# A change to a kernel

A Trainium2 kernel in raw Bass for eight cores. Each change is traced through the code before it is run; then its result is given, and at the end why.

## The inputs

From the reference program:

~~~python
D_MODEL = 1024
BATCH = 8
SEQ = 2048
DEPTH = 1
D_CONV = D_MODEL // 2
CONV_WIDTH = 3
N_HEADS = 8
N_KV_HEADS = 2
HEAD_DIM = 64
D_ATTN = N_HEADS * HEAD_DIM
IDX_HEADS = 8
IDX_DIM = 64
TOPK_MAX = 256
Q_BLOCK = 128
N_BRANCH = 2
D_FF = 4 * D_MODEL
LN_EPS = 1e-5
ALPHA = (2 * DEPTH) ** 0.25
BETA = (8 * DEPTH) ** -0.25
IN_SIZES = (D_CONV, D_CONV, D_CONV,
            N_HEADS * HEAD_DIM, N_KV_HEADS * HEAD_DIM, N_KV_HEADS * HEAD_DIM,
            IDX_HEADS * IDX_DIM, IDX_DIM, IDX_HEADS,
            N_BRANCH * D_MODEL)
D_IN = sum(IN_SIZES)
def setup_inputs(seed: int = 0) -> dict:
    key = jax.random.key(seed)
    ks = jax.random.split(key, 16)
    f32 = jnp.float32
    nrm = lambda k, shape, scale: jax.random.normal(k, shape, f32) * scale
    x = jax.random.normal(ks[0], (BATCH, SEQ, D_MODEL), f32)
    w_in = nrm(ks[1], (DEPTH, D_MODEL, D_IN), D_MODEL ** -0.5)
    conv_w = nrm(ks[2], (DEPTH, CONV_WIDTH, D_CONV), CONV_WIDTH ** -0.5)
    idx_k_norm_g = 1.0 + nrm(ks[3], (DEPTH, IDX_DIM), 0.02)
    idx_k_norm_b = nrm(ks[4], (DEPTH, IDX_DIM), 0.02)
    w_branch = nrm(ks[5], (DEPTH, N_BRANCH, D_CONV, D_MODEL), BETA * D_CONV ** -0.5)
    w_o = nrm(ks[6], (DEPTH, D_MODEL, D_MODEL), BETA * D_MODEL ** -0.5)
    ln1_g = 1.0 + nrm(ks[7], (DEPTH, D_MODEL), 0.02)
    ln1_b = nrm(ks[8], (DEPTH, D_MODEL), 0.02)
    w_up = nrm(ks[9], (DEPTH, D_MODEL, D_FF), BETA * D_MODEL ** -0.5)
    w_down = nrm(ks[10], (DEPTH, D_FF, D_MODEL), BETA * D_FF ** -0.5)
    ln2_g = 1.0 + nrm(ks[11], (DEPTH, D_MODEL), 0.02)
    ln2_b = nrm(ks[12], (DEPTH, D_MODEL), 0.02)
    return {"x": x, "w_in": w_in, "conv_w": conv_w,
            "idx_k_norm_g": idx_k_norm_g, "idx_k_norm_b": idx_k_norm_b,
            "w_branch": w_branch, "w_o": w_o, "ln1_g": ln1_g, "ln1_b": ln1_b,
            "w_up": w_up, "w_down": w_down, "ln2_g": ln2_g, "ln2_b": ln2_b}
~~~

## The kernel

This version passes the check below. Parts that the changes do not touch are left out, as marked.

~~~python
import numpy as np
import ml_dtypes
import concourse.bass as bass
import concourse.mybir as mybir
from concourse.bass_utils import run_bass_kernel_spmd
F32 = mybir.dt.float32
BF16 = mybir.dt.bfloat16
ALU = mybir.AluOpType
AF = mybir.ActivationFunctionType
AX = mybir.AxisListType
S = 2048
D = 1024
NT = S // 128
NCH = D // 128
D_IN = 4936
DFF = 4096
NF = DFF // 128
ALPHA = 2.0 ** 0.25
LN_EPS = 1e-5
TOPK = 256
NIT = 10
NEG = -1.0e30
MASKNEG = -30000.0
PAIRS = 7
RELUS = 8
C_B, C_C, C_U, C_Q, C_K, C_V, C_QI, C_KI, C_WI, C_GA, C_GB = 0, 512, 1024, 1536, 2048, 2176, 2304, 2816, 2880, 2888, 3912
KB = 1024
class Signal:
    def __init__(self, nc, name, counts):
        self.title = name
        self.sem = nc.alloc_semaphore(name)
        self.count = 0
        self.known = name in counts
        self.counts = counts.setdefault(name, {})
    def on(self, event, by=1):
        self.count += by
        self.counts[event] = self.count
        return self.sem, by
    def name(self, event):
        self.counts[event] = self.count
    def at(self, event):
        if self.known and event not in self.counts and min([x for x in event if isinstance(x, int)], default=0) >= 0:
            raise KeyError((self.title, event))
        return self.sem, self.counts.get(event, 0)
    def all(self, events):
        return self.sem, max(self.at(e)[1] for e in events)
    def now(self):
        return self.sem, self.count
class Engine:
    def __init__(self, eng):
        self.eng = eng
        self.passed = {}
    def wait_ge(self, sem, count):
        if count > self.passed.get(sem.num, 0):
            self.passed[sem.num] = count
            self.eng.wait_ge(sem, count)
class Bank:
    def __init__(self, psum, number, before):
        self.f32 = psum[:, number * 512:(number + 1) * 512]
        self.bf16 = self.f32.bitcast(BF16)
        self.number = number
        self.before = before
        self.freed = []
    def free(self, signal, event):
        self.freed.append((signal.title, event))
class Banks:
    def __init__(self, nc, released, planned):
        self.psum = nc.alloc_psum_tensor("psum", [128, 4096], F32)
        self.planned = planned
        self.groups = {}
        self.latest = {}
        self.released = released
    def take(self, group):
        b = self.planned[group]
        before = self.latest.get(b)
        self.latest[b] = group
        self.groups[group] = Bank(self.psum, b, self.released.get(before, ()))
        return self.groups[group]
    def of(self, group):
        return self.groups[group]
def ix_cols(i, kc):
    return min(512, 128 * (i + 1) - kc * 512)
def at_cols(m, j):
    return 512 * (m + 1) - max(512 * m, 128 * j)
def n_kc(i):
    return (128 * (i + 1) + 511) // 512
IX = [(i, kc, h) for i in range(2, NT) for kc in range(n_kc(i)) for h in range(8)]
IX_AT = {x: n for n, x in enumerate(IX)}
AT = [(m, hp, j) for m in range(4) for hp in range(4) for j in range(4 * m + 4)]
AT_AT = {x: n for n, x in enumerate(AT)}
def at_all(kind, ms):
    return [(kind, m, hp, j) for m in ms for hp in range(4) for j in range(4 * m + 4)]
def ixa_all(m):
    return [("ixa",) + x for x in IX if x[0] // 4 == m]
def merge_all(kinds, ms=range(4)):
    return [(kind, dc, m) for kind in kinds for m in ms for dc in range(NCH)]
def ym_all():
    return [("ym", m, hp) for m in range(4) for hp in range(4)]
def proj_all():
    return [(kind, j, 3) for kind in ("qi", "q") for j in range(4)] + [("k", 3), ("v", 3)]
def before(table, n, back):
    return table[n - back] if n >= back else (n - back,)
def proj_units(m):
    tiles = range(4 * m, 4 * m + 4)
    units = [("x", t) for t in tiles]
    if m < 3:
        units += [("xl", t + 4) for t in tiles]
    units += [("ki", m)] + [("qi", j, m) for j in range(4)] + [("kn", m), ("kit", m)]
    return units + [("q", j, m) for j in range(4)] + [("k", m), ("v", m)]
def index_units(p):
    units = []
    for i in (2 * p, 2 * p + 1):
        units.append(("dw", i))
        for kc in range(n_kc(i)):
            units += [("ixa", i, kc, h) for h in range(8)] + [("ixb", i, kc, h) for h in range(8)] + [("ixe", i, kc)]
        units.append(("range", i))
    return units
def bisect_units(p):
    units = []
    for it in range(NIT):
        units += [("bis", 2 * p, it), ("bis", 2 * p + 1, it)]
    for i in (2 * p, 2 * p + 1):
        units += [("mask", i)] + [("mk", i, j0) for j0 in range(0, i + 1, 8)]
    return units
def attention_units(m):
    units = []
    for hp in range(4):
        for j in range(4 * m + 4):
            units += [("sc", m, hp, j), ("pv", m, hp, j)]
        units += [("nrm", m, hp, 0), ("nrm", m, hp, 1), ("rcp", m, hp), ("ym", m, hp)]
    return units
def conv_units():
    units = [("cw", 0), ("cw", 1)]
    for j in range(4):
        for m in range(4):
            units += [("cc", j, m), ("cu", j, m), ("cb", j, m)]
        if j < 2:
            units.append(("cw", j + 2))
    return units
def merge_units(m):
    units = [("ya", m)]
    for dc in range(NCH):
        units += [("ga", dc, m), ("gb", dc, m), ("pp", dc, m)]
    return units
def norm_units(tiles):
    units = []
    for t in tiles:
        units += [("wo", t), ("ln", t), ("lh", t), ("nb", t), ("hT", t)]
        if t + 3 < NT:
            units.append(("xr", t + 3))
    return units
# ... lines 152 to 174 left out
    def __init__(self, engine, unit, us, after, take, frees, lag):
        self.engine, self.unit, self.us, self.after = engine, unit, us, after
        self.take, self.frees, self.lag = take, frees, lag
def mm(n):
    return n / 2400 + 0.004
def act_us(n):
    return 0.17 + n / 1200
def dve_us(n):
    return 0.16 + n / 960
def evict_us(n, packed=1):
    return act_us(n), 0.16 + n / (960 * packed)
def parts_of(u):
    kind = u[0]
    out = []
    def all_on(engine, units):
        return [(engine, x) for x in units]
    def part(engine, us, after=(), take=(), frees=(), lag=0.0):
        out.append(Part(engine, u, us, [a for a in after if min([x for x in a[1] if isinstance(x, int)], default=0) >= 0], take, frees, lag))
    if kind == "const":
# ... lines 194 to 211 left out
    elif kind in ("qi", "q", "k", "v"):
        m = u[-1]
        part("pe", 8 * mm(512), [("any", ("x", 4 * m + t)) for t in range(4)] + [("pool", ("xl", 3)) if kind == "qi" else ("pool", ("load", "w_q"))], take=[u])
        after = [("pe", u)]
# ... lines 216 to 221 left out
        part("any", (0.8, 1.0) if kind == "v" else evict_us(512), after, frees=[u])
    elif u == ("load", "w_q"):
        part("pool", 10.0, lag=6.0)
    elif kind == "dw":
        i = u[1]
        part("pool", 1.92, [("dve", ("ki", i // 4)), ("pe", ("ixb", i - 2, n_kc(i - 2) - 1, 7) if i >= 4 else ("ixb", -1))])
    elif kind == "ixa":
        _, i, kc, h = u
        n, m = ix_cols(i, kc), i // 4
        part("pe", mm(n), [("any", ("kit", kc)), ("any", ("qi", h // 2, m))], take=[u])
        part("any", evict_us(n), [("pe", u), ("pe", ("ixb",) + before(IX, IX_AT[i, kc, h], RELUS))], frees=[u])
    elif kind == "ixb":
        _, i, kc, h = u
        after = [("any", ("ixa", i, kc, h)), ("pool", ("dw", i))]
        if h > 0:
            after.append(("pe", ("ixb", i, kc, h - 1)))
        part("pe", mm(ix_cols(i, kc)), after, take=[("sacc", i, kc)] if h == 0 else [])
    elif kind == "ixe":
        _, i, kc = u
        after = [("pe", ("ixb", i, kc, 7))]
# ... lines 242 to 250 left out
        _, i, it = u
        n = 128 * (i + 1)
        after = [("pool", ("bis", i, it - 1)), ("dve", ("range", i))]
# ... lines 254 to 258 left out
        part("dve", 0.3 + 0.6 * 0.128 * (u[1] + 1), [("pool", ("bis", u[1], NIT - 1))])
    elif kind == "mk":
        _, i, j0 = u
        m, nb = i // 4, min(8, i + 1 - j0)
        part("pe", nb * 0.06, [("dve", ("mask", i))], take=[u])
        part("any", evict_us(128 * nb, 2), [("pe", u)] + (all_on("pe", at_all("sc", [m - 2])) if m > 1 else []), frees=[u])
    elif kind == "sc":
        _, m, hp, j = u
        n = at_cols(m, j)
        after = [("any", ("q", hp, m)), ("any", ("k", j // 4)), ("dve", ("const",))]
        for i in range(max(2, 4 * m), 4 * m + 4):
            after += [("any", ("mk", i, j0)) for j0 in range(0, i + 1, 8)]
        part("pe", 4 * mm(n), after, take=[u + (0,), u + (1,)])
        part("act", 2 * act_us(n), [("pe", u), ("pe", ("pv",) + before(AT, AT_AT[m, hp, j], 4))], frees=[u + (0,), u + (1,)])
    elif kind == "pv":
        _, m, hp, j = u
        after = [("act", ("sc", m, hp, j)), ("any", ("v", j // 4))]
        if j > 0:
            after.append(("pe", ("pv", m, hp, j - 1)))
        part("pe", 2 * mm(at_cols(m, j)), after, take=[("acc", m, hp, 0), ("acc", m, hp, 1)] if j == 0 else [])
    elif kind == "nrm":
        _, m, hp, g = u
        n = 4 * m + hp
        after = [("pe", ("pv", m, hp, 4 * m + 3)), ("sp", ("nrm", (n - 2) // 4, (n - 2) % 4, g)), ("dve", ("ym", (n - 2) // 4, (n - 2) % 4))]
        part("any", evict_us(512), after, frees=[("acc", m, hp, g)])
        part("sp", 0.1, [("any", u), ("dve", ("rcp", (n - 2) // 4, (n - 2) % 4))], lag=2.2)
# ... lines 285 to 292 left out
    elif kind in ("cc", "cu", "cb"):
# ... lines 294 to 301 left out
            part("act", 0.72, [("dve", u), ("dve", ("cb",) + last)])
        else:
            part("dve", 2.2, [("pe", u), ("act", ("cu", j, m)), ("sp", ("cb", (n - 2) // 4, (n - 2) % 4))], frees=[u])
            part("sp", 0.1, [("dve", u)], lag=2.5)
    elif u == ("load", "w_g"):
        part("pool", 3.6, all_on("dve", [("mask", i) for i in range(2, NT)]), lag=22.0)
    elif u == ("load", "w_p"):
        part("pool", 2.7, [("pool", ("load", "w_g"))] + [("pe", ("mk", i, j0)) for i in (14, 15) for j0 in (0, 8)] + [("pe", ("ixb", 15, 3, 7))], lag=14.0)
    elif u == ("load", "w_o"):
        part("pool", 2.0, all_on("pe", at_all("sc", [3])), lag=14.0)
        part("sp", 0.2, all_on("pe", at_all("pv", [3])), lag=5.0)
    elif kind == "ya":
        m = u[1]
        part("sp", 0.1, [("sp", ("cb", j, x)) for j in range(4) for x in range(m + 1)] + all_on("pe", merge_all(["pp"], [m - 2]) if m > 1 else ixa_all(2) + ixa_all(3)), lag=3.5)
    elif kind in ("ga", "gb"):
        dc, m = u[1:]
        n = 8 * m + dc
        part("pe", 8 * mm(512), [("pool", ("load", "w_g"))], take=[u])
        part("act", act_us(512), [("pe", u), ("dve", ("pp", (n - 2) % 8, (n - 2) // 8) if n > 1 else ("pp", -1)), ("pe", ("ixb", 15, 3, 7))], frees=[u])
# ... lines 321 to 324 left out
        after = [("pe", u), ("act", ("ga", dc, m)), ("act", ("gb", dc, m)), ("pool", ("pp", (n - 2) % 8, (n - 2) // 8) if n > 1 else ("pp", -1))]
# ... lines 326 to 358 left out
        _, g, f = u
# ... lines 360 to 367 left out
        _, g, t = u
# ... lines 369 to 381 left out
URGENT = ("bis", "mask", "mk", "range", "ixe", "nrm", "rcp", "ym", "dw")
EARLY = ("const", "xl", "x", "ki", "kn", "kit", "qi", "q", "k", "v", "ixa", "ixb", "sc", "pv", "cc", "cu", "cb", "mk")
def banks_for(group):
    kind = group[0]
    if kind == "acc":
        return (6, 7)
    if kind == "sacc":
        return (5,)
    if kind in ("wo", "hT", "up", "down") or (kind in ("ga", "gb", "pp") and group[2] > 0):
        return tuple(range(8))
    return tuple(range(5))
# ... lines 393 to 472 left out
    def choose(groups, bank_free, now):
        taken = []
        for g in groups:
            usable = [b for b in banks_for(g) if bank_free[b] <= now and b not in taken]
            if not usable:
                return None
            taken.append(min(usable, key=lambda b: bank_free[b]))
        return taken
class Ctx:
    pass
def declare(nc, counts, released, plan):
# ... lines 484 to 486 left out
    def din(name, shape, dt=F32):
        return nc.dram_tensor(name, list(shape), dt, kind="ExternalInput").ap()
# ... lines 489 to 505 left out
    k.out_d = nc.dram_tensor("out", [S, D], F32, kind="ExternalOutput").ap()
    k.h_scr = nc.dram_tensor("h_scr", [S, D], F32, kind="Internal").ap()
    k.y_scr = nc.dram_tensor("y_scr", [128, 4, S], BF16, kind="Internal").ap()
    k.r_scr = nc.dram_tensor("r_scr", [2, 2, 512], F32, kind="Internal").ap()
# ... lines 510 to 514 left out
    nc.alloc_sbuf_tensor("slab", [128, int(nc.sbuf_usable_end) - base - 64], mybir.dt.uint8)
    def at(offset, name, shape, dt):
        t = nc.alloc_sbuf_tensor_at(name, [128] + list(shape), dt, offset=base + int(offset))
        return t[tuple(slice(None) for _ in range(len(shape) + 1))]
    k.ident = at(0, "ident", [128], BF16)
# ... lines 520 to 527 left out
    k.sm = [[at(2304 + 256 * (2 * i + e), "tk%d%d" % (i, e), [64], F32) for e in range(2)] for i in range(2)]
# ... lines 529 to 538 left out
    k.kT = at(58 * KB, "kT", [S], BF16)
    k.V = [at((62 + 4 * g) * KB, "V%d" % g, [NT, 128], BF16) for g in range(2)]
    k.y_bT = [at((70 + 4 * m) * KB, "y_bT%d" % m, [4, 512], BF16) for m in range(4)]
    k.maskT = [at((86 + 12 * i) * KB, "maskT%d" % i, [12 + 4 * i, 512], BF16) for i in range(2)]
    k.score = [at((114 + 8 * i) * KB, "score%d" % i, [S], F32) for i in range(4)]
    k.xb = [at((114 + 8 * i + 6) * KB, "xb%d" % i, [D], BF16) for i in range(4)]
    k.junk = [at((146 + 4 * e) * KB, "junk%d" % e, [S], BF16) for e in range(2)]
    k.rtmp = [at((154 + i) * KB, "rtmp%d" % i, [512], BF16) for i in range(8)]
    k.dw = [at((162 + 2 * i) * KB, "dw%d" % i, [8, 128], BF16) for i in range(2)]
    k.ptile = [at((166 + i) * KB, "pt%d" % i, [512], BF16) for i in range(8)]
    k.yt = [[at((174 + 4 * i + 2 * g) * KB, "yt%d%d" % (i, g), [512], F32) for g in range(2)] for i in range(2)]
    k.rcb = [at((182 + 2 * i) * KB, "rcb%d" % i, [512], F32) for i in range(2)]
    k.w_qi = at(186 * KB, "w_qi", [NCH, 512], BF16)
    k.w_q = at(194 * KB, "w_q", [NCH, 512], BF16)
    k.w_k = at(202 * KB, "w_k", [NCH, 128], BF16)
    k.w_v = at(204 * KB, "w_v", [NCH, 128], BF16)
    k.w_kw = at(206 * KB, "w_kw", [NCH, 72], BF16)
    k.w_cv = [[at((186 + 6 * i + 2 * s) * KB, "w_cv%d%d" % (i, s), [NCH, 128], BF16) for s in range(3)] for i in range(2)]
    k.c_sb = at(198 * KB, "c_sb", [512], F32)
# ... lines 558 to 577 left out
    k.ps = Banks(nc, released, plan.bank)
    k.signals = {}
    def signal(name):
        k.signals[name] = Signal(nc, name, counts)
        return k.signals[name]
# ... lines 583 to 601 left out
    def by(unit):
        return k.dve_done if plan.who.get(unit) == "dve" else k.act_done
    k.by = by
    return k
def pe_program(k, units):
    nc, ps, by = k.nc, k.ps, k.by
    pe = Engine(nc.tensor)
    done, act, dve, pool = k.pe_done, k.act_done, k.dve_done, k.pool_done
    def bank(group):
        b = ps.take(group)
        for signal, event in b.before:
            pe.wait_ge(*k.signals[signal].at(event))
        return b
    def project(group, p, w, x, rows, n=NCH):
        for c in range(n):
            i = nc.tensor.matmul(p, w(c), x[:, c, rows], start=(c == 0), stop=(c == n - 1))
        i.then_inc(*done.on(group))
    for u in units:
        kind = u[0]
# ... lines 621 to 646 left out
        elif kind in ("qi", "q", "k"):
# ... lines 648 to 650 left out
            for t in range(4 * m, 4 * m + 4):
                pe.wait_ge(*by(("x", t)).at(("x", t)))
            if kind == "k":
                project(u, b.f32, lambda c: k.w_k[:, c, :], k.xT, slice(m * 512, (m + 1) * 512))
# ... lines 655 to 657 left out
        elif kind == "v":
# ... lines 659 to 661 left out
            for t in range(4 * m, 4 * m + 4):
                pe.wait_ge(*by(("x", t)).at(("x", t)))
                for c in range(NCH):
                    i = nc.tensor.matmul(b.f32[:, (t % 4) * 128:(t % 4 + 1) * 128], k.xT[:, c, t * 128:(t + 1) * 128], k.w_v[:, c, :],
                                         start=(c == 0), stop=(c == NCH - 1))
            i.then_inc(*done.on(u))
        elif kind == "ixa":
            _, i_, kc, h = u
            n, m, e2 = ix_cols(i_, kc), i_ // 4, h % 2
            b = bank(u)
            pe.wait_ge(*by(("kit", kc)).at(("kit", kc)))
            pe.wait_ge(*by(("qi", h // 2, m)).at(("qi", h // 2, m)))
            nc.tensor.matmul(b.f32[:, 0:n], k.qiT[m % 2][64 * e2:64 * e2 + 64, h // 2, (i_ % 4) * 128:(i_ % 4 + 1) * 128],
                             k.kiT2[64 * e2:64 * e2 + 64, kc * 512:kc * 512 + n], start=True, stop=True).then_inc(*done.on(u))
        elif kind == "ixb":
            _, i_, kc, h = u
# ... lines 678 to 681 left out
            pe.wait_ge(*pool.at(("dw", i_)))
            pe.wait_ge(*by(a).at(a))
            nc.tensor.matmul(ps.of(("sacc", i_, kc)).f32[:, 0:n], k.dw[i_ % 2][:, h, :], k.rtmp[IX_AT[i_, kc, h] % RELUS][:, 0:n],
                             start=(h == 0), stop=(h == 7)).then_inc(*done.on(u))
# ... lines 686 to 693 left out
        elif kind == "sc":
            _, m, hp, j = u
            n = at_cols(m, j)
            c0 = 512 - n
            banks = [bank(u + (g,)) for g in range(2)]
            pe.wait_ge(*by(("q", hp, m)).at(("q", hp, m)))
            pe.wait_ge(*by(("k", j // 4)).at(("k", j // 4)))
            for g in range(2):
                nc.tensor.matmul(banks[g].f32[:, 0:n], k.kT[64 * g:64 * g + 64, j * 128:(j + 1) * 128], k.qT[m][64 * g:64 * g + 64, hp, c0:512],
                                 start=True, stop=False)
            for i_ in range(max(2, 4 * m), 4 * m + 4):
                for j0 in range(0, i_ + 1, 8):
                    pe.wait_ge(*by(("mk", i_, j0)).at(("mk", i_, j0)))
            if m == 0:
                pe.wait_ge(*dve.at(("mask0",)))
            for g in range(2):
                nc.tensor.matmul(banks[g].f32[:, 0:n], k.ident, k.maskT[m % 2][:, j, c0:512], start=False, stop=True).then_inc(*done.on(u + (g,)))
            done.name(u)
        elif kind == "pv":
            _, m, hp, j = u
            n = at_cols(m, j)
            if j == 0:
                for g in range(2):
                    bank(("acc", m, hp, g))
            pe.wait_ge(*by(("v", j // 4)).at(("v", j // 4)))
            for g in range(2):
                pe.wait_ge(*act.at(("exp", m, hp, j, g)))
                nc.tensor.matmul(ps.of(("acc", m, hp, g)).f32[:, 512 - n:512], k.V[g][:, j, :], k.ptile[2 * (AT_AT[m, hp, j] % 4) + g][:, 0:n],
                                 start=(j == 0), stop=(j == 4 * m + 3)).then_inc(*done.on(u + (g,)))
            done.name(u)
        elif kind in ("cc", "cu", "cb"):
            j, m = u[1:]
            b = bank(u)
            w = k.w_cv[j % 2][("cc", "cu", "cb").index(kind)]
            pe.wait_ge(*k.cv_in[j % 2].at(("in", j)))
            project(u, b.f32, lambda c: w[:, c, :], k.xT, slice(m * 512, (m + 1) * 512))
        elif kind in ("ga", "gb"):
# ... lines 731 to 765 left out
        elif kind == "up":
# ... lines 767 to 770 left out
            for t in range(4 * g, 4 * g + 4):
                pe.wait_ge(*by(("hT", t)).at(("hT", t)))
            project(u, b.f32, lambda c: k.wup[n % 4][:, c, (f % 4) * 128:(f % 4 + 1) * 128], k.hT[g], slice(0, 512))
        elif kind == "down":
# ... lines 775 to 784 left out
def act_program(k, units):
    nc, ps, by = k.nc, k.ps, k.by
    act = Engine(nc.scalar)
    done, pe, dve, pool = k.act_done, k.pe_done, k.dve_done, k.pool_done
    for u in units:
        kind = u[0]
# ... lines 791 to 800 left out
        elif kind in ("qi", "q"):
# ... lines 802 to 805 left out
            elif kind == "q" and m == 3:
                act.wait_ge(*pe.all(at_all("sc", [0])))
            nc.scalar.copy(out=(k.qiT[m % 2] if kind == "qi" else k.qT[m])[:, j, :], in_=ps.of(u).f32).then_inc(*done.on(u))
            ps.of(u).free(done, u)
        elif kind == "k":
# ... lines 811 to 822 left out
        elif kind == "ixa":
            _, i_, kc, h = u
            n, r = ix_cols(i_, kc), IX_AT[i_, kc, h]
            act.wait_ge(*pe.at(u))
            act.wait_ge(*pe.at(("ixb",) + before(IX, r, RELUS)))
            nc.scalar.activation(out=k.rtmp[r % RELUS][:, 0:n], in_=ps.of(u).f32[:, 0:n], func=AF.Relu).then_inc(*done.on(u))
            ps.of(u).free(done, u)
        elif kind == "bis":
# ... lines 831 to 834 left out
            if it == 0:
                act.wait_ge(*dve.at(("tab", i_)))
                if i_ > 3:
                    act.wait_ge(*pe.all([("mk", i_ - 2, j0) for j0 in range(0, i_ - 1, 8)]))
            else:
                act.wait_ge(*pool.at(("mid", i_, it - 1)))
            act.wait_ge(*done.now())
            nc.scalar.activation(out=k.junk[0][:, 0:n], in_=k.score[2 * (p % 2)][:, 0:n], func=AF.Sign, bias=sm[:, 8:9], scale=1.0,
                                 accum_out=sm[:, 36 + it:37 + it]).then_inc(*done.on(("cnt", i_, it)))
        elif kind == "mk":
            _, i_, j0 = u
            m, off, nb = i_ // 4, i_ % 4 * 128, min(8, i_ + 1 - j0)
            act.wait_ge(*pe.at(u))
            if m > 1:
                act.wait_ge(*pe.all(at_all("sc", [m - 2])))
            nc.scalar.copy(out=k.maskT[m % 2][:, j0:j0 + nb, off:off + 128],
                           in_=ps.of(u).bf16[:, 0:nb * 128].rearrange("p (j t) -> p j t", j=nb)).then_inc(*done.on(u))
            ps.of(u).free(done, u)
        elif kind == "sc":
            _, m, hp, j = u
            n, a = at_cols(m, j), AT_AT[m, hp, j]
            for g in range(2):
                act.wait_ge(*pe.at(u + (g,)))
                act.wait_ge(*pe.at(("pv",) + before(AT, a, 4) + (g,)))
                nc.scalar.activation(out=k.ptile[2 * (a % 4) + g][:, 0:n], in_=ps.of(u + (g,)).f32[:, 0:n], func=AF.Exp, scale=0.125).then_inc(*done.on(("exp", m, hp, j, g)))
                ps.of(u + (g,)).free(done, ("exp", m, hp, j, g))
        elif kind == "nrm":
            _, m, hp, g = u
            n = 4 * m + hp
            b = ps.of(("acc", m, hp, g))
            act.wait_ge(*pe.at(("pv", m, hp, 4 * m + 3, g)))
            act.wait_ge(*dve.at(("ym", (n - 2) // 4, (n - 2) % 4)))
            act.wait_ge(*k.dens_in[n % 2][g].at(("in", n - 2)))
            nc.scalar.copy(out=k.yt[n % 2][g], in_=b.f32).then_inc(*done.on(u))
# ... lines 869 to 876 left out
        elif kind == "cu":
# ... lines 878 to 880 left out
            act.wait_ge(*dve.at(("cb", (n - 1) // 4, (n - 1) % 4)))
            nc.scalar.activation(out=k.cacc, in_=k.vpad[:, 2:514], func=AF.Identity, scale=k.convw[:, j * 3 + 2:j * 3 + 3]).then_inc(*done.on(("tap", j, m)))
        elif kind in ("ga", "gb"):
            dc, m = u[1:]
# ... lines 885 to 888 left out
            if n < 2:
                act.wait_ge(*pe.at(("ixb", 15, 3, 7)))
            nc.scalar.activation(out=k.sg[s][n % 2], in_=ps.of(u).f32, func=AF.Tanh, scale=0.5).then_inc(*done.on(u))
            ps.of(u).free(done, u)
        elif kind == "ln":
# ... lines 894 to 898 left out
            act.wait_ge(*dve.all(ym_all()))
            nc.scalar.activation(out=k.nn[t % 3], in_=k.xr[t % 3], func=AF.Identity, bias=mv[:, 4:5], scale=mv[:, 2:3]).then_inc(*done.on(u))
        elif kind == "nb":
            t = u[1]
# ... lines 903 to 931 left out
def dve_program(k, units):
    nc, ps, by = k.nc, k.ps, k.by
    v = Engine(nc.vector)
    done, pe, act, pool = k.dve_done, k.pe_done, k.act_done, k.pool_done
    def stats(r, st, mv, name, t, before):
        for q in range(2):
            v.wait_ge(*done.at(("res" + name, t, q)))
            nc.vector.bn_stats(out=st[:, q * 6:(q + 1) * 6], in_=r[:, q * 512:(q + 1) * 512]).then_inc(*done.on(("st" + name, t)))
        v.wait_ge(*done.now())
        v.wait_ge(*act.at(before))
        nc.vector.bn_aggr(out=mv[:, 0:2], in_=st[:, 0:12]).then_inc(*done.on(("var" + name, t)))
    def scaled_mean(mv, name, t):
        v.wait_ge(*pool.at(("rstd" + name, t)))
        nc.vector.scalar_tensor_tensor(out=mv[:, 4:5], in0=mv[:, 0:1], scalar=-1.0, in1=mv[:, 2:3], op0=ALU.mult,
                                       op1=ALU.mult).then_inc(*done.on(("nmr" + name, t)))
    def residual(t, name, alpha, banks, loaded):
        r = k.xr[t % 3]
        for half in range(2):
            b = ps.of(banks + (half,))
            v.wait_ge(*pe.at(banks + (half,)))
            v.wait_ge(*loaded)
            nc.vector.scalar_tensor_tensor(out=r[:, half * 512:(half + 1) * 512], in0=r[:, half * 512:(half + 1) * 512], scalar=alpha,
                                           in1=b.f32, op0=ALU.mult, op1=ALU.add).then_inc(*done.on(("res" + name, t, half)))
            b.free(done, ("res" + name, t, half))
    for u in units:
        kind = u[0]
# ... lines 958 to 963 left out
                nc.vector.tensor_copy(out=k.maskT[0][:, j, 128 * j:128 * j + 128], in_=k.triT).then_inc(*done.on(("mask0",)))
# ... lines 965 to 1001 left out
        elif kind in ("qi", "q"):
# ... lines 1003 to 1008 left out
            nc.vector.tensor_copy(out=(k.qiT[m % 2] if kind == "qi" else k.qT[m])[:, j, :], in_=ps.of(u).f32).then_inc(*done.on(u))
# ... lines 1010 to 1030 left out
        elif kind == "ixe":
# ... lines 1032 to 1046 left out
            if nd > 0:
                nc.vector.tensor_scalar(out=sc[:, 0:nd], in0=b.f32[:, 0:nd], scalar1=0.0, scalar2=NEG, op0=ALU.add, op1=ALU.max,
                                        accum_out=sm[:, kc:kc + 1]).then_inc(*done.on(u))
            if nd < n:
                nc.vector.tensor_tensor(out=sc[:, nd:n], in0=b.f32[:, nd:n], in1=k.negtri, op=ALU.add).then_inc(*done.on(u))
            b.free(done, u)
        elif kind == "range":
# ... lines 1054 to 1058 left out
            for kc in range(n_kc(i_)):
                v.wait_ge(*done.at(("ixe", i_, kc)))
            nc.vector.tensor_reduce(out=sm[:, parts:parts + 1], in_=sc[:, 128 * i_:128 * i_ + 128], axis=AX.X, op=ALU.max).then_inc(*done.on(("top", i_)))
            nc.vector.tensor_reduce(out=sm[:, 6:7], in_=sc[:, 0:TOPK], axis=AX.X, op=ALU.min).then_inc(*done.on(("lo", i_)))
            v.wait_ge(*done.now())
            nc.vector.tensor_reduce(out=sm[:, 5:6], in_=sm[:, 0:parts + 1], axis=AX.X, op=ALU.max).then_inc(*done.on(("hi", i_)))
            v.wait_ge(*done.now())
            nc.vector.tensor_tensor(out=sm[:, 7:8], in0=sm[:, 5:6], in1=sm[:, 6:7], op=ALU.subtract).then_inc(*done.on(("R", i_)))
            v.wait_ge(*done.now())
            nc.vector.tensor_scalar(out=sm[:, 16:36], in0=k.pow2, scalar1=sm[:, 7:8], scalar2=None, op0=ALU.mult).then_inc(*done.on(("tab", i_)))
            nc.vector.scalar_tensor_tensor(out=sm[:, 8:9], in0=sm[:, 7:8], scalar=0.5 if e else -0.5, in1=sm[:, 6:7], op0=ALU.mult,
                                           op1=ALU.add if e else ALU.subtract).then_inc(*done.on(("tab", i_)))
        elif kind == "bis":
# ... lines 1072 to 1075 left out
            if it == 0:
                v.wait_ge(*done.at(("tab", i_)))
                if i_ > 3:
                    v.wait_ge(*pe.all([("mk", i_ - 2, j0) for j0 in range(0, i_ - 1, 8)]))
            else:
                v.wait_ge(*pool.at(("mid", i_, it - 1)))
                v.wait_ge(*done.at(("cnt", i_, it - 1)))
            nc.vector.tensor_scalar(out=k.junk[1][:, 0:n], in0=k.score[2 * (p % 2) + 1][:, 0:n], scalar1=sm[:, 8:9], scalar2=0.0,
                                    op0=ALU.is_ge, op1=ALU.add, accum_out=sm[:, 36 + it:37 + it]).then_inc(*done.on(("cnt", i_, it)))
        elif kind == "mask":
            i_ = u[1]
            p, e = i_ // 2, i_ % 2
            n = 128 * (i_ + 1)
            v.wait_ge(*pool.at(("tau", i_)))
            if e == 0:
                v.wait_ge(*act.at(("cnt", i_, NIT - 1)))
            else:
                v.wait_ge(*done.at(("cnt", i_, NIT - 1)))
            nc.vector.tensor_scalar(out=k.junk[e][:, 0:n], in0=k.score[2 * (p % 2) + e][:, 0:n], scalar1=k.sm[p % 2][e][:, 10:11], scalar2=MASKNEG,
                                    op0=ALU.is_lt, op1=ALU.mult).then_inc(*done.on(u))
        elif kind == "mk":
            _, i_, j0 = u
            m, off, nb = i_ // 4, i_ % 4 * 128, min(8, i_ + 1 - j0)
            v.wait_ge(*pe.at(u))
            if m > 1:
                v.wait_ge(*pe.all(at_all("sc", [m - 2])))
            nc.vector.tensor_copy(out=k.maskT[m % 2][:, j0:j0 + nb, off:off + 128],
                                  in_=ps.of(u).bf16[:, 0:nb * 128].rearrange("p (j t) -> p j t", j=nb)).then_inc(*done.on(u))
            ps.of(u).free(done, u)
        elif kind == "nrm":
            _, m, hp, g = u
            n = 4 * m + hp
            b = ps.of(("acc", m, hp, g))
            v.wait_ge(*pe.at(("pv", m, hp, 4 * m + 3, g)))
            v.wait_ge(*done.at(("ym", (n - 2) // 4, (n - 2) % 4)))
            v.wait_ge(*k.dens_in[n % 2][g].at(("in", n - 2)))
# ... lines 1112 to 1119 left out
        elif kind == "ym":
# ... lines 1121 to 1123 left out
            for g in range(2):
                half, a = slice(64 * g, 64 * g + 64), ("nrm", m, hp, g)
                v.wait_ge(*by(a).at(a))
                nc.vector.tensor_tensor(out=k.y_bT[m][half, hp, :], in0=k.yt[n % 2][g][half, :], in1=k.rcb[n % 2][half, :], op=ALU.mult).then_inc(*done.on(u))
        elif kind == "cc":
            j, m = u[1:]
# ... lines 1130 to 1134 left out
        elif kind == "cu":
# ... lines 1136 to 1144 left out
            v.wait_ge(*pe.at(u))
            v.wait_ge(*by(("cc", j, m)).at(("cc", j, m)))
            nc.vector.tensor_tensor(out=k.vpad[:, 2:514], in0=ps.of(u).f32, in1=k.c_sb, op=ALU.mult).then_inc(*done.on(u))
            ps.of(u).free(done, u)
# ... lines 1149 to 1217 left out
def pool_program(k, units):
    nc = k.nc
    p = Engine(nc.gpsimd)
    done, pe, act, dve = k.pool_done, k.pe_done, k.act_done, k.dve_done
    def load_in(name, dst, col0, ncols):
        nc.gpsimd.dma_start(out=dst, in_=k.w_in_v[:, :, col0:col0 + ncols]).then_inc(*k.w_in_s[name].on("in", 16))
    def rstd(mean_var, var_out, out, eps, event):
        nc.gpsimd.tensor_scalar(out=var_out, in0=mean_var, scalar1=eps, scalar2=None, op0=ALU.add).then_inc(*done.on(event))
        p.wait_ge(*done.now())
        p.wait_ge(*dve.at(("half",)))
        nc.gpsimd.tensor_tensor(out=out, in0=var_out, in1=k.half[:, 0:out.shape[-1]], op=ALU.pow).then_inc(*done.on(event))
    for u in units:
        kind = u[0]
# ... lines 1231 to 1250 left out
        elif kind == "dw":
            i_ = u[1]
            p.wait_ge(*dve.at(("wi", i_ // 4)))
            if i_ >= 4:
                p.wait_ge(*pe.at(("ixb", i_ - 2, n_kc(i_ - 2) - 1, 7)))
            nc.gpsimd.tensor_tensor(out=k.dw[i_ % 2], in0=k.ident.unsqueeze(1).broadcast_to([128, 8, 128]), in1=k.wi[:, i_, :].unsqueeze(2).broadcast_to([128, 8, 128]),
                                    op=ALU.mult).then_inc(*done.on(u))
        elif kind == "bis":
            _, i_, it = u
# ... lines 1260 to 1266 left out
            p.wait_ge(*(dve if e else act).at(("cnt", i_, it)))
            nc.gpsimd.tensor_scalar(out=tq, in0=cnt, scalar1=thr, scalar2=1.0, op0=ALU.subtract, op1=ALU.min).then_inc(*done.on(("tq", i_, it)))
            p.wait_ge(*done.now())
            nc.gpsimd.tensor_scalar(out=tq, in0=tq, scalar1=0.0, scalar2=r2, op0=ALU.max, op1=ALU.mult).then_inc(*done.on(("tr", i_, it)))
            p.wait_ge(*done.now())
            nc.gpsimd.tensor_tensor(out=mid, in0=npl, in1=tq, op=ALU.add if e else ALU.subtract).then_inc(*done.on(("mid", i_, it)))
            if it == NIT - 1:
                p.wait_ge(*done.now())
                nc.gpsimd.tensor_tensor(out=sm[:, 10:11], in0=mid, in1=r1, op=ALU.subtract if e else ALU.add).then_inc(*done.on(("tau", i_)))
                if e == 0:
                    p.wait_ge(*done.now())
                    nc.gpsimd.tensor_scalar(out=sm[:, 10:11], in0=sm[:, 10:11], scalar1=-1.0, scalar2=0.0, op0=ALU.mult, op1=ALU.add).then_inc(*done.on(("tau", i_)))
        elif kind == "cw":
            j = u[1]
# ... lines 1281 to 1284 left out
            for s, c0 in enumerate((C_C, C_U, C_B)):
                nc.gpsimd.dma_start(out=k.w_cv[j % 2][s], in_=k.w_in_v[:, :, c0 + j * 128:c0 + (j + 1) * 128]).then_inc(*k.cv_in[j % 2].on(("in", j), 16))
        elif u == ("load", "w_g"):
            p.wait_ge(*dve.all([("mask", i) for i in range(2, NT)]))
            for s, c0 in enumerate((C_GA, C_GB)):
                for half in range(2):
                    nc.gpsimd.dma_start(out=k.w_g[s][:, :, half * 512:(half + 1) * 512], in_=k.w_in_v[:, :, c0 + half * 512:c0 + half * 512 + 512]).then_inc(*k.w_in_s["w_g%d" % s].on("in", 16))
        elif u == ("load", "w_p"):
            p.wait_ge(*pe.all([("mk", i, j0) for i in (14, 15) for j0 in (0, 8)]))
            p.wait_ge(*pe.at(("ixb", 15, 3, 7)))
            nc.gpsimd.dma_start(out=k.w_p[0], in_=k.w_br_d[0].rearrange("(k p) n -> p k n", p=128)).then_inc(*k.w_in_s["w_p0"].on("in", 16))
            for g in range(2):
                nc.gpsimd.dma_start(out=k.w_p[1][64 * g:64 * g + 64], in_=k.w_br_d[1][256 * g:256 * g + 256].rearrange("(h p) n -> p h n", p=64)).then_inc(*k.w_in_s["w_p1"].on("in", 16))
        elif u == ("load", "w_o"):
            p.wait_ge(*pe.all(at_all("sc", [3])))
            for q in range(2):
                nc.gpsimd.dma_start(out=k.w_o[:, 4 * q:4 * q + 4, :], in_=k.w_o_v[:, 4 * q:4 * q + 4, :]).then_inc(*k.w_in_s["w_o"].on("in", 16))
        elif kind == "wup":
            n = u[1]
            fq = n % 8
            if n < 4:
                p.wait_ge(*pe.all(merge_all(["ga", "gb"])))
            else:
                p.wait_ge(*pe.all([("up", (n - 4) // 8, (n - 4) % 8 * 4 + x) for x in range(4)]))
# ... lines 1309 to 1318 left out
        elif kind == "pp":
# ... lines 1320 to 1325 left out
            if m == 3:
                p.wait_ge(*pe.all(at_all("sc", [3])))
            nc.gpsimd.tensor_tensor(out=k.mT[m][:, dc, :], in0=k.tm[0][n % 2], in1=k.tm[1][n % 2], op=ALU.add).then_inc(*done.on(u))
        elif kind in ("ln", "l2"):
# ... lines 1330 to 1340 left out
    nc, by = k.nc, k.by
# ... lines 1342 to 1344 left out
        kind = u[0]
# ... lines 1346 to 1405 left out
def walk(counts, released, plan):
    nc = bass.Bass("TRN2", target_bir_lowering=False)
    k = declare(nc, counts, released, plan)
    pe_program(k, plan.order["pe"])
    act_program(k, plan.order["act"])
    dve_program(k, plan.order["dve"])
    pool_program(k, plan.order["pool"])
    sp_program(k, plan.order["sp"])
    released.update({g: tuple(b.freed) for g, b in k.ps.groups.items()})
    return nc
def build_program():
    counts, released, plan = {}, {}, Plan()
    walk(counts, released, plan)
    return walk(counts, released, plan)
def _host_consts():
    ident = np.eye(128, dtype=np.float32).astype(ml_dtypes.bfloat16)
    tri = np.triu(np.ones((128, 128), dtype=np.float32)).T
    negtri = np.where(tri > 0, 0.0, NEG).astype(np.float32)
    k = np.arange(NIT)
    p2 = np.concatenate([2.0 ** -(k + 2.0), 2.0 * 2.0 ** -(k + 2.0)]).astype(np.float32)
    pow2 = np.ascontiguousarray(np.broadcast_to(p2[None, :], (128, 2 * NIT))).astype(np.float32)
    tri_t = np.where(tri.T > 0, 0.0, MASKNEG).astype(ml_dtypes.bfloat16)
    return ident, negtri, tri_t, pow2
def _bcast(v, n=128):
    v = np.asarray(v, dtype=np.float32).reshape(1, -1)
    return np.ascontiguousarray(np.broadcast_to(v, (n, v.shape[1])))
def make_in_maps(inputs, cores):
    ident, negtri, tri_t, pow2 = _host_consts()
# ... lines 1434 to 1457 left out
def kernel(**inputs):
    nc = build_program()
    in_maps = make_in_maps(inputs, list(range(8)))
    res = run_bass_kernel_spmd(nc, in_maps, core_ids=list(range(8)))
    out = np.stack([np.asarray(r["out"], dtype=np.float32) for r in res.results], axis=0)
    return out
~~~

## The check

Each version is built for the chip and then run in the instruction-level simulator with its race detector on. The run must end, and the outputs must be finite and agree with the reference within bounds. A version can fail by a data race, a semaphore race, a deadlock, NaN or inf, wrong values, a read of memory that it has not written, or a refusal by the build. The simulator fills memory that was never written with NaN and refuses most reads of bytes that still belong to an earlier tile.

## Change 1, to the kernel above

~~~diff
--- before.py
+++ after.py
@@ -21,6 +21,7 @@
 NIT = 10
 NEG = -1.0e30
 MASKNEG = -30000.0
+KEEP = 3.0e38
 PAIRS = 7
 RELUS = 8
 C_B, C_C, C_U, C_Q, C_K, C_V, C_QI, C_KI, C_WI, C_GA, C_GB = 0, 512, 1024, 1536, 2048, 2176, 2304, 2816, 2880, 2888, 3912
@@ -78,6 +79,7 @@
         return self.groups[group]
     def of(self, group):
         return self.groups[group]
+CLIPPED = (3,)
 def ix_cols(i, kc):
     return min(512, 128 * (i + 1) - kc * 512)
 def at_cols(m, j):
@@ -228,7 +230,7 @@
     elif kind == "ixa":
         _, i, kc, h = u
         n, m = ix_cols(i, kc), i // 4
-        part("pe", mm(n), [("any", ("kit", kc)), ("any", ("qi", h // 2, m))], take=[u])
+        part("pe", mm(n), [("any", ("kit", kc)), ("any", ("qi", h // 2, m)), ("pe", ("ixb",) + before(IX, IX_AT[i, kc, h], RELUS))], take=[u])
         part("any", evict_us(n), [("pe", u), ("pe", ("ixb",) + before(IX, IX_AT[i, kc, h], RELUS))], frees=[u])
     elif kind == "ixb":
         _, i, kc, h = u
@@ -265,14 +267,17 @@
     elif kind == "sc":
         _, m, hp, j = u
         n = at_cols(m, j)
-        after = [("any", ("q", hp, m)), ("any", ("k", j // 4)), ("dve", ("const",))]
-        for i in range(max(2, 4 * m), 4 * m + 4):
-            after += [("any", ("mk", i, j0)) for j0 in range(0, i + 1, 8)]
-        part("pe", 4 * mm(n), after, take=[u + (0,), u + (1,)])
+        after = [("any", ("q", hp, m)), ("any", ("k", j // 4)), ("dve", ("const",)), ("pe", ("pv",) + before(AT, AT_AT[m, hp, j], 4))]
+        masked = [("any", ("mk", i, j0)) for i in range(max(2, 4 * m), 4 * m + 4) for j0 in range(0, i + 1, 8)]
+        if m in CLIPPED:
+            part("dve", 0.2 + n / 960, [("act", u)] + masked)
+        else:
+            after += masked
+        part("pe", (2 if m in CLIPPED else 4) * mm(n), after, take=[u + (0,), u + (1,)])
         part("act", 2 * act_us(n), [("pe", u), ("pe", ("pv",) + before(AT, AT_AT[m, hp, j], 4))], frees=[u + (0,), u + (1,)])
     elif kind == "pv":
         _, m, hp, j = u
-        after = [("act", ("sc", m, hp, j)), ("any", ("v", j // 4))]
+        after = [("dve" if m in CLIPPED else "act", ("sc", m, hp, j)), ("any", ("v", j // 4))]
         if j > 0:
             after.append(("pe", ("pv", m, hp, j - 1)))
         part("pe", 2 * mm(at_cols(m, j)), after, take=[("acc", m, hp, 0), ("acc", m, hp, 1)] if j == 0 else [])
@@ -308,7 +313,7 @@
     elif u == ("load", "w_p"):
         part("pool", 2.7, [("pool", ("load", "w_g"))] + [("pe", ("mk", i, j0)) for i in (14, 15) for j0 in (0, 8)] + [("pe", ("ixb", 15, 3, 7))], lag=14.0)
     elif u == ("load", "w_o"):
-        part("pool", 2.0, all_on("pe", at_all("sc", [3])), lag=14.0)
+        part("pool", 2.0, all_on("dve", at_all("sc", [3])), lag=14.0)
         part("sp", 0.2, all_on("pe", at_all("pv", [3])), lag=5.0)
     elif kind == "ya":
         m = u[1]
@@ -545,6 +550,7 @@
     k.junk = [at((146 + 4 * e) * KB, "junk%d" % e, [S], BF16) for e in range(2)]
     k.rtmp = [at((154 + i) * KB, "rtmp%d" % i, [512], BF16) for i in range(8)]
     k.dw = [at((162 + 2 * i) * KB, "dw%d" % i, [8, 128], BF16) for i in range(2)]
+    k.pt2 = at(166 * KB, "pt2", [4, 2, 512], BF16)
     k.ptile = [at((166 + i) * KB, "pt%d" % i, [512], BF16) for i in range(8)]
     k.yt = [[at((174 + 4 * i + 2 * g) * KB, "yt%d%d" % (i, g), [512], F32) for g in range(2)] for i in range(2)]
     k.rcb = [at((182 + 2 * i) * KB, "rcb%d" % i, [512], F32) for i in range(2)]
@@ -700,14 +706,15 @@
             pe.wait_ge(*by(("k", j // 4)).at(("k", j // 4)))
             for g in range(2):
                 nc.tensor.matmul(banks[g].f32[:, 0:n], k.kT[64 * g:64 * g + 64, j * 128:(j + 1) * 128], k.qT[m][64 * g:64 * g + 64, hp, c0:512],
-                                 start=True, stop=False)
-            for i_ in range(max(2, 4 * m), 4 * m + 4):
-                for j0 in range(0, i_ + 1, 8):
-                    pe.wait_ge(*by(("mk", i_, j0)).at(("mk", i_, j0)))
-            if m == 0:
-                pe.wait_ge(*dve.at(("mask0",)))
-            for g in range(2):
-                nc.tensor.matmul(banks[g].f32[:, 0:n], k.ident, k.maskT[m % 2][:, j, c0:512], start=False, stop=True).then_inc(*done.on(u + (g,)))
+                                 start=True, stop=m in CLIPPED).then_inc(*done.on(u + (g,)))
+            if m not in CLIPPED:
+                for i_ in range(max(2, 4 * m), 4 * m + 4):
+                    for j0 in range(0, i_ + 1, 8):
+                        pe.wait_ge(*by(("mk", i_, j0)).at(("mk", i_, j0)))
+                if m == 0:
+                    pe.wait_ge(*dve.at(("mask0",)))
+                for g in range(2):
+                    nc.tensor.matmul(banks[g].f32[:, 0:n], k.ident, k.maskT[m % 2][:, j, c0:512], start=False, stop=True).then_inc(*done.on(u + (g,)))
             done.name(u)
         elif kind == "pv":
             _, m, hp, j = u
@@ -717,7 +724,7 @@
                     bank(("acc", m, hp, g))
             pe.wait_ge(*by(("v", j // 4)).at(("v", j // 4)))
             for g in range(2):
-                pe.wait_ge(*act.at(("exp", m, hp, j, g)))
+                pe.wait_ge(*(dve.at(("sc", m, hp, j)) if m in CLIPPED else act.at(("exp", m, hp, j, g))))
                 nc.tensor.matmul(ps.of(("acc", m, hp, g)).f32[:, 512 - n:512], k.V[g][:, j, :], k.ptile[2 * (AT_AT[m, hp, j] % 4) + g][:, 0:n],
                                  start=(j == 0), stop=(j == 4 * m + 3)).then_inc(*done.on(u + (g,)))
             done.name(u)
@@ -1091,8 +1098,18 @@
                 v.wait_ge(*act.at(("cnt", i_, NIT - 1)))
             else:
                 v.wait_ge(*done.at(("cnt", i_, NIT - 1)))
-            nc.vector.tensor_scalar(out=k.junk[e][:, 0:n], in0=k.score[2 * (p % 2) + e][:, 0:n], scalar1=k.sm[p % 2][e][:, 10:11], scalar2=MASKNEG,
-                                    op0=ALU.is_lt, op1=ALU.mult).then_inc(*done.on(u))
+            kept = i_ // 4 in CLIPPED
+            nc.vector.tensor_scalar(out=k.junk[e][:, 0:n], in0=k.score[2 * (p % 2) + e][:, 0:n], scalar1=k.sm[p % 2][e][:, 10:11], scalar2=KEEP if kept else MASKNEG,
+                                    op0=ALU.is_ge if kept else ALU.is_lt, op1=ALU.mult).then_inc(*done.on(u))
+        elif kind == "sc":
+            _, m, hp, j = u
+            n = at_cols(m, j)
+            pt = k.pt2[:, AT_AT[m, hp, j] % 4, :, 0:n]
+            for i_ in range(4 * m, 4 * m + 4):
+                for j0 in range(0, i_ + 1, 8):
+                    v.wait_ge(*by(("mk", i_, j0)).at(("mk", i_, j0)))
+            v.wait_ge(*act.at(("exp", m, hp, j, 1)))
+            nc.vector.tensor_tensor(out=pt, in0=pt, in1=k.maskT[m % 2][:, j, 512 - n:512].unsqueeze(1).broadcast_to([128, 2, n]), op=ALU.min).then_inc(*done.on(u))
         elif kind == "mk":
             _, i_, j0 = u
             m, off, nb = i_ // 4, i_ % 4 * 128, min(8, i_ + 1 - j0)
@@ -1296,7 +1313,7 @@
             for g in range(2):
                 nc.gpsimd.dma_start(out=k.w_p[1][64 * g:64 * g + 64], in_=k.w_br_d[1][256 * g:256 * g + 256].rearrange("(h p) n -> p h n", p=64)).then_inc(*k.w_in_s["w_p1"].on("in", 16))
         elif u == ("load", "w_o"):
-            p.wait_ge(*pe.all(at_all("sc", [3])))
+            p.wait_ge(*dve.all(at_all("sc", [3])))
             for q in range(2):
                 nc.gpsimd.dma_start(out=k.w_o[:, 4 * q:4 * q + 4, :], in_=k.w_o_v[:, 4 * q:4 * q + 4, :]).then_inc(*k.w_in_s["w_o"].on("in", 16))
         elif kind == "wup":
~~~

### Trace

1. Hunks in order.
   - `KEEP = 3.0e38` and `CLIPPED = (3,)`: new constants.
   - Plan `ixa`: the PE part gains a dependency on the `ixb` eight places back.
   - Plan `sc`: the PE part gains `pv` four back. For m=3 the `mk` dependencies move to a new DVE part, and the PE cost halves.
   - Plan `pv`: for m=3 it follows the DVE's `sc`. Plan `w_o`: it follows the DVE's `sc` for m=3.
   - `k.pt2`: a [4,2,512] BF16 view at 166 KB, over `ptile`.
   - PE `sc`: the first matmul pair now increments, and the mask pair is dropped for m=3.
   - PE `pv`: waits on DVE `sc` for m=3.
   - DVE `mask`: 3e38 where kept and 0 elsewhere, for tiles 12 to 15. New DVE `sc`: an in-place min.
   - Pool `w_o`: waits on `dve.all(at_all("sc", [3]))`.

2. Arithmetic for m=3. Previously exp took `score + MASKNEG`; now exp takes the raw score and `min(exp, mask)` follows. For a kept key the mask is 1.0 × 3.0e38. The immediate is fp32, and the bf16 limit is about 3.39e38, so rounding into `junk` stays finite. For a rejected key the mask is 0 × 3.0e38 = 0, and min(positive, 0) = 0. Can the raw exp overflow? q and k come from unit-variance x and weights scaled by `D_MODEL ** -0.5`, so the 64-term dot product has a spread near 8, and 0.125 brings it near 1. Its exp is far below 3e38. Unmasked future keys have the same size. The values agree with the old form, where exp of about -3750 was 0.

3. Is the causal part still present in the mask? `ixe` adds `k.negtri`, which holds -1e30 above the diagonal, so `is_ge` tau gives 0 there, the exact complement of the former `is_lt`. All of tiles 12..15 go through `mask`, since units run over i from 2. Tiles of m=1 in the same `maskT[1]` have i//4 = 1, so `kept` is false and they keep MASKNEG.

4. Passage of 3e38 through the PE and PSUM. `mk` is read as `ps.of(u).bf16[...]`, then copied to bf16 `maskT`. The PE issue lines of `mk` are left out. Either way the result is finite: an identity product gives 3e38·1 + 0·finite, and a transpose of finite values is finite. No inf enters, so no 0·inf appears.

5. Mask coverage by loops. `at_cols(3,0)` = 2048−1536 = 512, columns 0:512. At j=13: 2048−1664 = 384, columns 128:512, tiles 13, 14 and 15. At j=15: n=128, columns 384:512, tile 15 only. Tile 12 writes j0=0 with nb=8, then j0=8 with nb=5, so j 0..12; tile 15 writes j 0..15. Every element read at (j, column) has i ≥ j and was written by `mk`. The DVE waits on `mk` for i 12..15 with j0 in {0, 8}, through `by`, so it also covers its own evictions, which the Trainium skill says a same-engine read needs.

6. View `pt2`. `pt2[:, a, g, :]` starts at 166 KB + (2a+g)·1024 bytes, and `ptile[2*a+g]` at (166+2a+g) KB. These are identical: first a=0 at 166 and 167, last a=3 at 172 and 173; the end, 174 KB, is where `yt` starts. Bytes 0:n of each half were written by ACT's exp of that same (m,hp,j). Nothing unwritten is read, and both names address the same bytes.

7. Order of exp, min and pv. The DVE waits on `act.at(("exp", m, hp, j, 1))`; that cumulative count includes g=0, and the Trainium skill gives ScalarE a strict FIFO queue. PE `pv` then waits on `dve.at(("sc", m, hp, j))` for each g. ACT's next write to the slot, a+4, waits on `("pv",) + before(AT, a, 4) + (g,)`, which lies behind the DVE write. At the m=2 to m=3 boundary, a=96 reuses slot 0 after `pv` of a=92, which waited on ACT as before. RAW, WAW and WAR are covered.

8. Legality of the min. The AP is [128,2,n], all SBUF, with both tensor inputs and the output from partition 0; `in1` repeats with a zero step. The in-place output has exactly `in0`'s pattern, and VectorE `tensor_tensor` has no 2-port mode, by its perf-mode table in the Trainium skill, so the half-split overlap hazard does not arise. `ALU.min` is already used on Pool; as a VectorE tensor operation it is a compare form like max.

9. PE counts for m<3. `done.on(u + (g,))` now runs twice. From count c: first pair c+1, c+2; second pair c+3, c+4. Does a reader wait too low? `self.counts[event] = self.count` overwrites, so `u+(0,)` ends at c+3 and `u+(1,)` at c+4. PE is walked before the readers, and matmuls complete in program order, so ACT waits for the mask matmul. There are 96 non-clipped units, so 192 extra increments, consistent in both walks. For m=3 the counts are c+1, c+2 with `start=True, stop=True`, a complete one-matmul group.

10. PSUM release. Banks of `sc` are still freed by the exp event in ACT. The DVE touches no PSUM here, so the freeing event is still the last reader.

11. Reuse of `maskT[1]` (98 KB to 114 KB). The `mk` of m=3 overwrites m=1's masks after `pe.all(at_all("sc", [1]))`; m=1 is not clipped, so PE is still that reader. After m=3 the reader is the DVE, and `w_o` now waits on all its `sc` events. Pool's `pp` for m=3 still waits on `pe.all(at_all("sc", [3]))`. Could `mT[3]` overlay `maskT[1]`? Its address is left out. Its inputs are the branch products of m=3, which need `y_bT[3]` and hence every `ym` of m=3, behind `nrm`, `pv` and the DVE's `sc`. The PE lines of `pp` are left out, but the values depend on it.

12. Deadlock. The added plan edges point backwards: `ixa` number n to `ixb` n−8, always in the preceding group of eight heads; `sc` a to `pv` a−4. Negative indices are filtered in `part`. The chain is PE `sc`, ACT exp, DVE min, PE `pv`, with no edge back into the same unit. The plan's DVE dependencies (`act` u and all `mk`) equal the code's waits. `Plan` itself is left out, but its parts may already name several engines, as `nrm` and `cb` do.

13. Names. `dve` exists in `pe_program` and `pool_program`, and `act` in `dve_program`. `("sc",3,hp,j)` is recorded by `done.on(u)` in the DVE walk, so `at` finds it on the second walk. The branch `kind == "sc"` is reached only for m=3, as only then is a DVE part made.

14. Weighing. No fault was found in the printed lines. The riskiest new access is the in-place DVE write to `pt2` between ACT and PE; `pe.wait_ge(*(dve.at(("sc", m, hp, j)) ...` closes it on one side and `act.wait_ge(*pe.at(("pv",) + before(AT, a, 4) + (g,)))` on the other. The remaining doubt is the unseen planner and overlays. The forecast is a pass.

Verdict before the run: it passes the check (chance of passing: 88 in 100).

### Result

The version read memory that it had not written, or went out of bounds.

~~~text
RuntimeError: Attempt to read data for sbuf tensor pt2_103 (id: 67) accessed memory that's potentially conflicting with
  - pt0_104 (line 522, 
~~~

## Trying a fix

The message, cut after "line 522,", says that a read through `pt2_103` met bytes belonging to `pt0_104`. Counting the change's added lines, 522 is the `alloc_sbuf_tensor_at` call inside `at`. The new `k.pt2 = at(...)` line allocates a second tensor over `pt0` to `pt7`; step 6 shows equal addresses but not equal ownership. For m=3, hp=0, j=0, `AT_AT` is 16+32+48 = 96, slot 0. ACT's exp writes `ptile[0]`, so `pt0` owns those bytes, and the DVE min then reads them as `pt2`. The same slip waits behind it: the min writes as `pt2` and PE `pv` reads as `ptile`. All three accesses need one tensor. Deriving `ptile` from `pt2` supplies that in one line and keeps the two-half min.

~~~diff
--- before.py
+++ after.py
@@ -552,5 +552,5 @@
     k.dw = [at((162 + 2 * i) * KB, "dw%d" % i, [8, 128], BF16) for i in range(2)]
     k.pt2 = at(166 * KB, "pt2", [4, 2, 512], BF16)
-    k.ptile = [at((166 + i) * KB, "pt%d" % i, [512], BF16) for i in range(8)]
+    k.ptile = [k.pt2[:, i // 2, i % 2, :] for i in range(8)]
     k.yt = [[at((174 + 4 * i + 2 * g) * KB, "yt%d%d" % (i, g), [512], F32) for g in range(2)] for i in range(2)]
     k.rcb = [at((182 + 2 * i) * KB, "rcb%d" % i, [512], F32) for i in range(2)]
~~~

Every exp write, min and `pv` read now names the tensor `pt2`, at the addresses used before, so no second owner remains. Counts, waits and the 8 KB total stay the same. The remaining risks are a left-out overlay that now meets one larger tensor, and a second fault in the min or in what follows it, which the stopped run did not reach. The printed waits make both less likely than a pass. Chance of passing: 86 in 100.

The patched version passed the check.

The pass confirms that one owning tensor satisfies the checker for the exp write, the min and `pv`; the patched version was not run on a chip. Addresses, instructions and waits are those of change 1, so the patch quiets the check while the program does the same. It gives up nothing of the change. Two per-half `min` instructions on `ptile[2 * (a % 4) + g]`, without `pt2`, would also keep one tensor per access.

## Why change 1 failed

The deciding rule is the check's own statement that the simulator "refuses most reads of bytes that still belong to an earlier tile"; ownership goes by tensor, not by address. Before the change, ACT's exp and PE's `pv` both used `k.ptile`, so writer and reader shared a tensor.

In the printed lines only the checker has grounds to object: the waits order exp, min, `pv`, then the slot's next exp.

The trace in hindsight. Step 6 went wrong: "Nothing unwritten is read, and both names address the same bytes." Its addresses are right, and ACT had written the bytes; the error was to take that as permission to read them under another tensor's name. The two adjacent `at(...)` lines, the ACT output `k.ptile[2 * (a % 4) + g][:, 0:n]` and the DVE input `k.pt2[...]` showed a write under one name and a read under another.

Step 14 named the in-place write of this same DVE instruction as the riskiest access, but closed it with waits, which answer order and not ownership; the refused access is that instruction's read. Its "No fault was found in the printed lines" missed a fault whose lines are all printed, and its remaining doubt went to the unseen parts instead.

What step 8 says of access pattern, partitions and perf mode holds, but it did not ask which tensor owned the bytes. Step 9's count stands: 96 units with m below 3, hence 192 added increments. Steps 7 and 10 on ordering also stand. The patched version passed with the rest of the change as it was, so no second fault showed.

To carry over. When a change adds a second tensor over bytes that another tensor already holds, check for each read that the last write of those bytes went through the same tensor: this checker refuses most cross-name reads, and equal addresses and correct waits do not make those legal.
